# A change to a kernel

A Trainium2 kernel in raw Bass. Each change is traced through the code before it is run; then its result is given, and at the end why.

## The inputs

From the reference program:

~~~python
D_MODEL = 1024
BATCH = 1
SEQ = 512
DEPTH = 1
DEC_BATCH = 8
DEC_SEQ = 16
PAST_LEN = 512
CHUNK = 64
D_CONV = 1024
CONV_W = 3
N_RET_HEADS = 4
RET_DK = 256
RET_DV = 512
D_RET_QK = N_RET_HEADS * RET_DK
D_RET_V = N_RET_HEADS * RET_DV
D_FF = 2816
ROPE_BASE = 10000.0
LN_EPS = 1e-5
GN_EPS = 1e-6
ALPHA = (2 * DEPTH) ** 0.25
BETA = (8 * DEPTH) ** -0.25
SPLITS = (D_CONV, D_CONV, D_CONV, D_RET_QK, D_RET_QK, D_RET_V, D_RET_V, D_MODEL, D_MODEL)
D_IN = sum(SPLITS)
kernel_name = "hybrid_shortconv_retention_macaron_deepnorm_step"
_drawn_inputs = setup_inputs
def setup_inputs(seed: int = 0) -> dict:
    key = jax.random.key(seed)
    ks = jax.random.split(key, 24)
    f32 = jnp.float32
    def nrm(k, shape, scale):
        return jax.random.normal(k, shape, f32) * scale
    def gain(k):
        return 1.0 + nrm(k, (DEPTH, D_MODEL), 0.02)
    def bias(k):
        return nrm(k, (DEPTH, D_MODEL), 0.02)
    col_scale = jnp.concatenate([
        jnp.full((n,), BETA if i in (2, 5) else 1.0, f32) for i, n in enumerate(SPLITS)])
    return {
        "x_prompt": nrm(ks[0], (BATCH, SEQ, D_MODEL), 1.0),
        "x_sample": nrm(ks[1], (DEC_BATCH, DEC_SEQ, D_MODEL), 1.0),
        "cache_conv": nrm(ks[2], (DEPTH, DEC_BATCH, CONV_W - 1, D_CONV), 1.0),
        "state_ret": nrm(ks[3], (DEPTH, DEC_BATCH, N_RET_HEADS, RET_DK, RET_DV), 1.0),
        "ln1_g": gain(ks[4]),
        "ln1_b": bias(ks[5]),
        "ffn1_w_up": nrm(ks[6], (DEPTH, D_MODEL, 2 * D_FF), D_MODEL ** -0.5),
        "ffn1_w_down": nrm(ks[7], (DEPTH, D_FF, D_MODEL), BETA * D_FF ** -0.5),
        "w_in": nrm(ks[8], (DEPTH, D_MODEL, D_IN), D_MODEL ** -0.5) * col_scale,
        "conv_w": nrm(ks[9], (DEPTH, CONV_W, D_CONV), CONV_W ** -0.5),
        "w_conv_br": nrm(ks[10], (DEPTH, D_CONV, D_MODEL), BETA * D_CONV ** -0.5),
        "w_ret_br": nrm(ks[11], (DEPTH, D_RET_V, D_MODEL), BETA * D_RET_V ** -0.5),
        "w_out": nrm(ks[12], (DEPTH, D_MODEL, D_MODEL), BETA * D_MODEL ** -0.5),
        "ln2_g": gain(ks[13]),
        "ln2_b": bias(ks[14]),
        "ffn2_w_up": nrm(ks[15], (DEPTH, D_MODEL, 2 * D_FF), D_MODEL ** -0.5),
        "ffn2_w_down": nrm(ks[16], (DEPTH, D_FF, D_MODEL), BETA * D_FF ** -0.5),
        "ln3_g": gain(ks[17]),
        "ln3_b": bias(ks[18]),
    }
def setup_inputs(seed=0):
    import zlib
    import numpy as np
    out = dict(_drawn_inputs(seed))
    spreads = {}
    factors = {'ln2_g': 2.717, 'ln2_b': 2.836, 'ln3_g': 2.875, 'ln3_b': 2.903}
    for name, (base, spread) in spreads.items():
        noise = np.random.default_rng([zlib.crc32(name.encode()), seed]).standard_normal(out[name].shape)
        drawn = base * np.exp(spread * noise) if base else spread * noise
        out[name] = __import__('jax').numpy.asarray(drawn.astype(out[name].dtype))
    for name, factor in factors.items():
        out[name] = (out[name] * factor).astype(out[name].dtype)
    return out
~~~

## The kernel

This version passes the check below. Parts that the changes do not touch are left out, as marked.

~~~python
from contextlib import ExitStack
import concourse.bass as bass
import numpy as np
from concourse import mybir
D = 1024
NP, NS_, TS = 512, 8, 16
NT = NP + NS_ * TS
TT = NT // 128
PT = NP // 128
HALF = NT // 2
KT = D // 128
D_FF = 2816
FT = D_FF // 128
PAIRS = 10
GROUPS = (2, 4, 4, 4, 4, 4)
H, DK, DV = 4, 256, 512
PAST_LEN = 512
ALPHA = 2.0 ** 0.25
LN_EPS, GN_EPS = 1e-5, 1e-6
ROPE_BASE = 10000.0
EARLY = 3
FIRST_UNITS = 3
FIRST_HI = 4
IDLE_START, IDLE_TILE, IDLE_UNITS, IDLE_LATE = 24, 16, 16, 16
LEAD = 1
X_PIECES = [(half, range(k, k + 2)) for half in range(2) for k in range(0, KT, 2)]
NSPL = 3
FFN_CHUNKS = 4 + FT
QUADS = 2 * PAIRS
NQRAW = 2
HEAD_CHUNKS = 12
GATE_UNITS = 6
CHUNKS = 2 * FFN_CHUNKS + GATE_UNITS + KT + H * HEAD_CHUNKS + KT
HEAD_BANKS = 72
PROJECTIONS = [(what, j) for j, gates in enumerate((("gc1", "gr1"), ("gc2", "gr2"), ("gc3",), ()))
               for what in ("cc", "ch", "q", "k") + gates + ("cb",)]
QUAD_COUNT = (QUADS, len(PROJECTIONS), QUADS)
QUAD_START = (0, QUADS, QUADS + len(PROJECTIONS))
QUAD_GROUP = (4, len(PROJECTIONS), 4)
PROJ = QUAD_START[1]
PROJ_BANKS = 2 * 4 + 3 * QUADS + 2 * TT * len(GROUPS) + 2 * TT + 2 * 4
HEADS_BANKS = PROJ_BANKS + 3 * len(PROJECTIONS) + 1 + 2 * 2 + 2 * KT
def stage_of(n):
    return sum(n >= at for at in QUAD_START[1:])
def local(n):
    return n - QUAD_START[stage_of(n)]
def ffn_index(n):
    return n if n < QUADS else n - len(PROJECTIONS)
def banks_of(n):
    return 4 if n == QUAD_START[2] - 1 else 3
def is_gate(q):
    return PROJECTIONS[q][0][0] == "g"
def is_spilled(q):
    return PROJECTIONS[q][0] in ("q", "k") or is_gate(q)
def spills(q, parity):
    return sum(is_spilled(p) for p in range(parity, q, 2))
def gates_made(q):
    return 4 + sum(is_gate(p) for p in range(q + 1))
GATES = gates_made(len(PROJECTIONS) - 1) + 2
HT_S, HT_M, HT_Q, HT_K, HT_G, HT_W = 0, 512, 640, 768, 773, 776
class Count:
    def __init__(self, at=0):
        self.at = at
    def __call__(self, more=0):
        return self.at + more
    def past(self, n):
        return self.at >= n
    def add(self, k=1):
        self.at += k
A11, S12, A12, S3, A22, S4 = range(6)
SLOT = {A11: 0, S12: 1, A12: 3, S3: 4, A22: 5, S4: 6}
# ... lines 72 to 85 left out
PLACE = [{item: n for n, item in enumerate(operand_order(stage))} for stage in range(3)]
# ... lines 87 to 99 left out
LINK = [{item: n for n, item in enumerate(chain_order(stage))} for stage in range(3)]
def starts_group(n):
    return local(n) % QUAD_GROUP[stage_of(n)] == 0
def ends_group(n):
    return local(n) % QUAD_GROUP[stage_of(n)] == QUAD_GROUP[stage_of(n)] - 1
def ends_stage_at(n, more):
    return local(n) + more >= QUAD_COUNT[stage_of(n)]
def chained(n, product):
    stage = stage_of(n)
    return 4 * QUAD_START[stage] + LINK[stage][local(n), product] + 1
def operand(n, what):
    stage = stage_of(n)
    return 6 * QUAD_START[stage] + PLACE[stage][local(n), what] + 1
def transposed_bank(b, t, q):
    n = 2 * (t - EARLY) + q
    return b if t < EARLY else (b + 5 + n) % 8
def bank_roles(b):
    return (0, 6, 7) if b == 6 else (b, (b + 1) % 8, (b + 2) % 8)
def build_layer(nc, a):
    f32, f32r = mybir.dt.float32, mybir.dt.float32r
    ALU, ACT = mybir.AluOpType, mybir.ActivationFunctionType
    ctx = ExitStack()
    with ctx:
        def sb(name, shape, dt=f32):
            return ctx.enter_context(nc.sbuf_tensor(name, shape, dt))
        def sem(name):
            return ctx.enter_context(nc.semaphore(name))
# ... lines 127 to 149 left out
            def __init__(self, at=slab):
                self.at = at
            def take(self, name, shape, dt=f32):
                at = self.at
                self.at += -(-4 * int(np.prod(shape[1:])) // 32) * 32
                assert self.at <= end, (name, self.at, end)
                return nc.alloc_sbuf_tensor_at(name, shape, dt, offset=at)
        fm = Region()
        lng, lnb = fm.take("lng", [128, D]), fm.take("lnb", [128, D])
        after_ln = fm.at
        fz = Region(slab)
        sig, h32 = fz.take("sig", [128, NT]), fz.take("h32", [128, NT])
        pu = Region(slab).take("pu", [128, 2, 3, HALF])
        qraw = fm.take("qraw", [128, 2 * NQRAW, D])
        wqh, wql = fm.take("wqh", [128, 7, 512], f32r), fm.take("wql", [128, 7, 512], f32r)
        sums_at = fm.at
        th, tl = fm.take("th", [128, 4, 4 * HALF], f32r), fm.take("tl", [128, 4, 4 * HALF], f32r)
        t32 = nc.alloc_sbuf_tensor_at("t32", [128, 4, 4 * HALF], f32, offset=fm.at - 4 * 16 * HALF)
        qs = fm.take("quad_s", [128, 4, 512])
        h_at = fm.at
        hh = fm.take("hh", [128, max(GROUPS), NT], f32r)
        hl = fm.take("hl", [128, max(GROUPS), NT], f32r)
        xin = Region(h_at).take("xin", [128, KT, NT])
        ct = [nc.alloc_sbuf_tensor_at(f"ct{n}", [128, 4, NT], f32, offset=at + 4 * HALF)
              for n, at in enumerate((xh_at, xl_at))]
        def quad_tile(n):
            return ct[n][:, :, 0:HALF]
        pm = Region(h_at)
        ccbuf, cy = pm.take("ccbuf", [128, 4, HALF]), pm.take("cy", [128, 4, HALF])
        ctp = [pm.take(f"ctp{n}", [128, 4, HALF]) for n in range(2)]
        def result_tile(q):
            return ccbuf if PROJECTIONS[q][0] == "cc" else ctp[q % 2]
        hm = Region()
        cos, sin = hm.take("cos", [128, NT]), hm.take("sin", [128, NT])
        ht = hm.take("ht", [128, HT_W])
        state = hm.take("state", [128, 4, 2 * DV])
        og_at = hm.at
        qh, ql = hm.take("qh", [128, 2, NT], f32r), hm.take("ql", [128, 2, NT], f32r)
        kh, kl = hm.take("kh", [128, 2, NT], f32r), hm.take("kl", [128, 2, NT], f32r)
        om = Region(og_at)
        ogh, ogl = om.take("ogh", [128, 4, NT], f32r), om.take("ogl", [128, 4, NT], f32r)
        qx = hm.take("qx", [128, 2, 144])
        gate_r = Region(xh_at).take("gate_r", [128, KT, NT])
        mix = Region(xl_at).take("mix", [128, KT, NT])
        vh, vl = hm.take("vh", [128, PT, DV], f32r), hm.take("vl", [128, PT, DV], f32r)
        vs = hm.take("vs", [128, DV])
        on5 = Region(hm.at).take("on5", [128, DV])
        kd = hm.take("kd", [128, 2, DK])
        knh, knl = hm.take("knh", [128, PT, DK], f32r), hm.take("knl", [128, PT, DK], f32r)
        vp, kp = hm.take("vp", [128, 4, DV], f32r), hm.take("kp", [128, 4, DK], f32r)
        km = hm.take("km", [128, 4, DK], f32r)
        SC0 = [0, 512, 896, 1152, 1280]
        rot_at = hm.at
        ogt = Region(hm.at).take("ogt", [128, 1280])
        sc = hm.take("sc", [128, 1424])
        rot = Region(rot_at).take("rot", [128, 2, NT])
        on = Region(hm.at).take("on", [128, 5, DV])
        qkr = Region(hm.at)
        q_raw, k_raw = qkr.take("q_raw", [128, 2, NT]), qkr.take("k_raw", [128, 2, NT])
        sch, scl = hm.take("sch", [128, 1280], f32r), hm.take("scl", [128, 1280], f32r)
        rope = Region(hm.at).take("rope", [128, 2, NT])
        sk = Region(hm.at)
        k4 = [sk.take(n, [128, DK], f32r) for n in ("k4h", "k4l")]
        sv = Region(hm.at + 2 * 4 * NT)
        v4 = [sv.take(n, [128, DV], f32r) for n in ("v4h", "v4l")]
        sg = hm.take("sg", [128, 4, NT])
        sp = hm.take("sp", [128, 2, DV])
        z_kept = Region(sums_at).take("z_kept", [128, TT, D])
        cm = Region(sums_at)
        zh, zl = cm.take("zh", [128, KT, NT], f32r), cm.take("zl", [128, KT, NT], f32r)
        ps = ctx.enter_context(nc.psum_tensor("ps", [128, 8, 512], f32))
        raw_loaded = [sem(f"raw_loaded{i}") for i in range(NSPL)]
        hi_loaded = [sem(f"hi_loaded{i}") for i in range(NSPL)]
        chunk_split = sem("chunk_split")
        first_hi, first_low = sem("first_hi"), sem("first_low")
        quad_loaded = [sem(f"quad_loaded{i}") for i in range(2 * NQRAW)]
        pool_sums, dve_sums = sem("pool_sums"), sem("dve_sums")
        quad_hi, quad_ready = sem("quad_hi"), sem("quad_ready")
        chain_full, chain_copied = sem("chain_full"), sem("chain_copied")
        y_full = sem("y_full")
        c22_made, quad_summed = sem("c22_made"), sem("quad_summed")
        sig_made, h_summed, h_hi = sem("sig_made"), sem("h_summed"), sem("h_hi")
        t_summed, t_hi, t_ready = sem("t_summed"), sem("t_hi"), sem("t_ready")
        chunk_used = sem("chunk_used")
        psum_full, psum_free = sem("psum_full"), sem("psum_free")
        x_in = [sem(f"x_in{n}") for n in range(len(X_PIECES))]
        consts_in, z_in, ln_in, table_in, rope_in, cache_in = (
            sem(n) for n in ("consts_in", "z_in", "ln_in", "table_in", "rope_in", "cache_in"))
        gate_made, gates_saved = sem("gate_made"), sem("gates_saved")
        spilled = [sem(f"spilled{i}") for i in range(2)]
        last_gates_saved, mix_saved = sem("last_gates_saved"), sem("mix_saved")
        gate_c_in = [sem(f"gate_c_in{i}") for i in range(KT // 2)]
        conv_made, conv_hi = sem("conv_made"), sem("conv_hi")
        qk_in = sem("qk_in")
        gate_r_in, mix_in = ([sem(f"{name}{i}") for i in range(KT // 2)] for name in ("gate_r_in", "mix_in"))
        merged_sum, merged_hi, merged_ready = sem("merged_sum"), sem("merged_hi"), sem("merged_ready")
        dve_step = sem("dve_step")
        act_done = sem("act_done")
        x_ready = sem("x_ready")
        h_ready = sem("h_ready")
        plain_summed = sem("plain_summed")
        x_kept, x_low = sem("x_kept"), sem("x_low")
        z_ready = sem("z_ready")
        root_asked = sem("root_asked")
        head_ready = sem("head_ready")
        packed = sem("packed")
        keys_masked = sem("keys_masked")
        conv_ready = sem("conv_ready")
        state_in = [sem(f"state_in{i}") for i in range(4)]
        state_out = [sem(f"state_out{i}") for i in range(4)]
        z_saved, y_out, conv_out, sp_out = sem("z_saved"), sem("y_out"), sem("conv_out"), sem("sp_out")
        ones_made = sem("ones_made")
        block = ctx.enter_context(nc.Block())
        def cols(k, w, of):
            return of[:, k * w:(k + 1) * w]
        def quad_source(n, what):
            if what in (S12, S3, S4):
                return qs[:, 0:2, :] if what == S12 else qs[:, 2 if what == S3 else 3, :]
            r = qraw[:, 2 * (n % NQRAW) + (what != A11), :]
            return r[:, 512:1024] if what == A22 else r[:, 0:512]
        def quad_slot(of, what):
            at = SLOT[what]
            return of[:, at:at + 2, :] if what == S12 else of[:, at, :]
        def by_tile(v):
            return v.rearrange("p m (h c) -> p (m h) c", h=2)
        def tiles_of(v):
            return v[:, :, :].rearrange("p (m h) c -> p m (h c)", h=2)
        def four(v):
            return v.rearrange("p (a b) -> p a b", a=4)
        def pair(b):
            return ps[:, b:b + 2, 0:HALF]
        def two(v):
            return v.rearrange("p (a b) -> p a b", a=2)
        def one(v):
            return v.rearrange("p o k -> p (o k)")
        def gated_parts(n):
            dp, pt = (n // 2, n % 2) if n < 4 else (n - 4, None)
            dvs = slice(2 * dp, 2 * dp + 2)
            if n < 4:
                def part(t):
                    return t[:, dvs, 256 * pt:256 * pt + 256].rearrange("p k (t r) -> p t k r", t=2)
                tmp = ogt[:, 512 * pt:512 * pt + 512].rearrange("p (t k r) -> p t k r", t=2, k=2)
                return part(ogh), part(ogl), tmp, part(sg)
            at = 1024 if n == 4 else 0
            return (ogh[:, dvs, NP:NT], ogl[:, dvs, NP:NT],
                    ogt[:, at:at + 256].rearrange("p (k r) -> p k r", k=2), sg[:, dvs, NP:NT])
        U_V, U_SC, U_G, U_O0, U_OP, U_G2 = 0, 10, 14, 18, 19, 23
        U_O1, U_S1A, U_G3, U_T, U_SP, U_OUT, U_S1B, U_S0 = 25, 26, 30, 32, 38, 40, 44, 64
        SKIPPED = U_S0 - U_S1B - 4 - (2 * KT - 4)
        assert U_S0 + 8 == HEAD_BANKS
        @block.sync
        def _(sync):
            ck, qk = Count(), Count()
            def load(n):
                for _ in range(n):
                    c = ck.at
                    if c >= NSPL:
                        sync.wait_ge(chunk_used, c - NSPL + 1)
                    sync.dma_start(raw[:, c % NSPL, :], a["weights"][c]).then_inc(raw_loaded[c % NSPL], 16)
                    ck.add()
            def load_quad(stage):
                n = qk.at
                if n == QUAD_START[stage] + QUAD_COUNT[stage] + (NQRAW if stage == 0 else 0):
                    return
                for part, what in ((0, S3), (1, A22)):
                    slot = 2 * (n % NQRAW) + part
                    if n >= NQRAW:
                        sync.wait_ge(quad_ready, operand(n - NQRAW, what))
                    sync.dma_start(qraw[:, slot, :], a["quads"][2 * n + part]).then_inc(quad_loaded[slot], 16)
                qk.add()
            def load_x(n):
                half, ks = X_PIECES[n]
                c, f = slice(half * HALF, (half + 1) * HALF), slice(ks[0], ks[-1] + 1)
                sync.dma_start(xin[:, f, c], a["x_T"][:, f, c]).then_inc(x_in[n], 16)
            def ffn(k):
                if k == 0:
                    load_x(0)
                load(1)
                if k == 0:
                    load_x(2)
                    load_x(4)
                    load_x(6)
                load(2)
                if k == 1:
                    sync.wait_ge(merged_ready, KT)
                    for slot in range(4):
                        sync.wait_ge(state_out[slot], 32 * H)
                load_quad(2 * k)
                load_quad(2 * k)
                load(3)
                for g in range(1, len(GROUPS)):
                    load(2)
                    load_quad(2 * k)
                    load(1)
                    for _ in range(3):
                        load_quad(2 * k)
                    load(1)
            def spill(q):
                if not is_spilled(q):
                    return
                what, j = PROJECTIONS[q]
                if is_gate(q):
# ... lines 352 to 358 left out
            def projections():
                load(6)
                load_quad(1)
                load(1)
                sync.wait_ge(gate_made, 4)
                sync.dma_start(a["gate_c"][:, 0:2, :], yr[:, 0:2, :]).then_inc(gates_saved, 16)
                sync.dma_start(a["gate_r"][:, 0:2, :], yr[:, 2:4, :]).then_inc(gates_saved, 16)
                for q in range(1, len(PROJECTIONS)):
                    load_quad(1)
                    spill(q - 1)
                load(1)
                sync.wait_ge(conv_ready, KT)
                sync.wait_ge(gates_saved, 32)
                for p in range(2):
                    sync.wait_ge(spilled[p], 16 * spills(len(PROJECTIONS), p))
                for m in range(0, KT, 2):
                    sync.dma_start(yr[:, m:m + 2, :], a["gate_c"][:, m:m + 2, :]).then_inc(gate_c_in[m // 2], 16)
                load(1)
                sync.wait_ge(gate_made, GATES)
                sync.dma_start(a["gate_r"][:, 6:8, :], tiles_of(ccbuf)).then_inc(last_gates_saved, 16)
                load(KT - 3)
# ... lines 380 to 429 left out
            def ffn(k):
                if k == 1:
                    high(ck(3))
                    pool.wait_ge(z_ready, TT + EARLY)
                    low()
                    low()
                    low()
                sums(2 * k)
                if k == 1:
                    low()
                high(ck(2))
                low()
                low()
                sums(2 * k)
                for g in range(1, len(GROUPS)):
                    high(ck(3))
                    for _ in range(3):
                        sums(2 * k)
                        low()
                    sums(2 * k)
                    low()
            def projections():
                sums(1)
                high(ck(3))
                pool.wait_ge(z_ready, EARLY)
                low()
                low()
                low()
                low()
                sums(1)
                for _ in range(3):
                    sums(1)
                    low()
                for _ in range(len(PROJECTIONS) - 5):
                    sums(1)
# ... lines 465 to 499 left out
            def idle_products(n, b):
                for _ in range(n):
                    mm(ps[:, b, 0:HALF], ones[:, 0:128], ones[:, :], True, True)
# ... lines 503 to 669 left out
            def ffn(first):
                if not first:
                    first_units()
                if first:
                    pe.wait_ge(ones_made, 1)
                    idle_products(IDLE_START, 0)
                for u in range(0 if first else FIRST_UNITS, 4):
                    unit_of_chunk(x_wait=x_piece if first and u == 0 else None)
                n = 0 if first else QUAD_START[2]
                for g, tiles in enumerate(GROUPS):
                    led = None
                    if g:
                        for q in range(4):
                            led = quad(n)
                            n += 1
                    h0 = hr.at
                    if g == 0:
                        first_down()
                    elif g < len(GROUPS) - 1:
                        for half in range(2):
                            natural(tiles // 2, hh, hl, lambda k: pe.wait_ge(h_ready, h0 + k + 1),
                                    led=None if half else led)
                    else:
                        last_down(led, h0)
                    hr.add(tiles)
# ... lines 695 to 718 left out
            def begin_stage():
                to_T(range(EARLY))
                bk.add(2 * (TT - EARLY))
# ... lines 722 to 750 left out
            def head_wait():
                hd.add()
                pe.wait_ge(head_ready, hd())
# ... lines 754 to 839 left out
            def projections():
                first_units()
                for _ in range(4 - FIRST_UNITS):
                    unit_of_chunk()
                assert bk.at == PROJ_BANKS
                for q in range(len(PROJECTIONS)):
                    quad(PROJ + q)
                for _ in range(2):
                    unit_of_chunk()
                unit_of_chunk(zh, zl, lambda half, k: pe.wait_ge(conv_ready, k + 1))
                for _ in range(KT - 1):
                    unit_of_chunk(zh, zl)
# ... lines 852 to 864 left out
        def _(act):
            bk, root, ad, sn, hi, kept = (Count() for _ in range(6))
            roles, merged = {}, {}
            def result(ins):
                ad.add()
                ins.then_inc(act_done, 1)
            def copy(out, in_, **kw):
                return nc.scalar.activation(out, in_, ACT.Copy, **kw)
# ... lines 873 to 877 left out
            def ln_load(k):
                act.dma_start(lng[:, :], a[f"ln{k}_g"].to_broadcast([128, D])).then_inc(ln_in, 16)
                act.dma_start(lnb[:, :], a[f"ln{k}_b"].to_broadcast([128, D])).then_inc(ln_in, 16)
# ... lines 881 to 891 left out
            def chain_copy(n, product, out, **kw):
                act.wait_ge(chain_full, chained(n, product))
                copy(out, ps[:, roles[n][0], 0:HALF], **kw).then_inc(chain_copied, 1)
            def first_copy(n):
                chain_copy(n, P1, pu[:, n % 2, 0, :])
            def plain_hi(n):
                act.wait_ge(plain_summed, n + 1)
                result(copy(hh[:, n % 2, :], h32[:, :]))
# ... lines 900 to 903 left out
            def window(ffn):
                x_hi_parts(2 * ffn)
                if ffn == 0:
                    first_hi_part(3)
                    act.dma_start(z[:, 0:PT, :], a["x_prompt"].rearrange("(t p) d -> p t d", p=128)).then_inc(z_in, 16)
                    act.dma_start(z[:, PT, :], a["x_sample"]).then_inc(z_in, 16)
                n = QUAD_START[2 * ffn]
                b = full(2)
# ... lines 912 to 977 left out
            def ffn(k):
                window(k)
                for g in range(1, len(GROUPS)):
                    for q in range(4):
                        quad(QUAD_START[2 * k] + 4 * (g - 1) + q)
                    bk.add(2 * TT)
# ... lines 984 to 987 left out
            def z_save(t0, t1):
                act.wait_ge(z_ready, t1)
                act.dma_start(a["z_scratch"][:, t0:t1, :], z[:, t0:t1, :]).then_inc(z_saved, 16)
            def roots_and_to_T(saved):
                roots(0, EARLY)
# ... lines 993 to 1016 left out
            def first_hi_part(c, part=slice(0, D)):
                act.wait_ge(raw_loaded[c % NSPL], 16 * (c // NSPL + 1))
                copy(wh[:, c % NSPL, part], raw[:, c % NSPL, part]).then_inc(first_hi, 1)
# ... lines 1020 to 1032 left out
            def dram_state(t, group, slot, i):
                return a[t][4 * group + slot, bass.ds(i, 1)].rearrange("o (k p) e -> p (o k) e", p=128)
            def state_load(i, group):
                for slot in range(4):
                    act.dma_start(state[:, slot, :].rearrange("p (k e) -> p k e", k=2),
                                  dram_state("state_ret", group, slot, i)).then_inc(state_in[slot], 16)
            def table_load(i):
                act.dma_start(ht[:, :], one(a["tables"][bass.ds(i, 1)].rearrange("o p k -> p o k"))
                              ).then_inc(table_in, 16)
            def qk_load(i):
                for n, raw_tile in enumerate((q_raw, k_raw)):
                    act.dma_start(raw_tile[:, :, :], a["qk"][i, n]).then_inc(qk_in, 16)
            def unit_gate(out):
                b = full(2)
                nc.scalar.activation(two(out), pair(b), ACT.Sigmoid).then_inc(gate_made, 1)
            def projections():
                x_hi_parts(1)
                for what in (A11, S12):
                    quad_hi_part(PROJ, what)
                act.wait_ge(z_saved, 32)
                unit_gate(yr[:, 0, :])
                unit_gate(yr[:, 1, :])
                for what in (A12, S3, A22, S4):
                    quad_hi_part(PROJ, what)
                unit_gate(yr[:, 2, :])
                unit_gate(yr[:, 3, :])
                for q in range(len(PROJECTIONS)):
                    quad(PROJ + q)
                for k in range(KT):
                    act.wait_ge(conv_made, k // 2 + 1)
                    copy(zh[:, k, :], yr[:, k, :]).then_inc(conv_hi, 1)
                for m in range(2):
                    unit_gate(tiles_of(ccbuf)[:, m, :])
                for m in range(0, KT, 2):
                    bk.add(4)
                    act.wait_ge(psum_free, bk())
                    act.dma_start(a["mix"][:, m:m + 2, :], yr[:, m:m + 2, :]).then_inc(mix_saved, 16)
                    if m == 0:
                        act.dma_start(cos[:, :], a["cos"]).then_inc(rope_in, 16)
                        act.dma_start(sin[:, :], a["sin"]).then_inc(rope_in, 16)
                        table_load(0)
                        act.wait_ge(last_gates_saved, 16)
                        for p in range(2):
                            act.wait_ge(spilled[p], 16 * spills(len(PROJECTIONS), p))
                        qk_load(0)
                        state_load(0, 0)
                        act.dma_start(a["conv_state"], cout[:, :, :, :]).then_inc(conv_out, 16)
            def merge_hi(ms):
                for m in ms:
                    act.wait_ge(merged_sum, m + 1)
                    copy(xh[:, m, :], yr[:, m, :]).then_inc(merged_hi, 1)
            def pack(i, out, parts):
                for n, part in enumerate(parts):
                    for g in range(4):
                        copy(out[32 * n:32 * n + 32, g, :], part[32 * g:32 * g + 32, :].bitcast(f32)
                             ).then_inc(packed, 1)
            def masked_keys(group):
                for bb in range(4):
                    st = 4 * group + bb
                    copy(km[:, bb, :], kp[:, st // 2, :].bitcast(f32),
                         scale=odd_even[:, st % 2:st % 2 + 1]).then_inc(keys_masked, 1)
            def state_store(i, group, slots, use):
                for n, slot in enumerate(slots):
                    act.wait_ge(psum_free, bk(use + 2 * n + 2 - bk.at))
                    act.dma_start(dram_state("ret_sample", group, slot, i),
                                  state[:, slot, :].rearrange("p (k e) -> p k e", k=2)
                                  ).then_inc(state_out[slot], 16)
            def head(i):
                u0 = bk.at
                if i:
                    act.wait_ge(psum_free, bk())
                    table_load(i)
                    for slot in range(4):
                        act.wait_ge(state_out[slot], i * 32)
                    state_load(i, 0)
                bk.add(U_V)
                for t in range(TT):
                    b = full()
                    result(copy(vh[:, t, :] if t < PT else v4[0][:, :], ps[:, b, :]))
                result(copy(vs[:, :], ps[:, b, :]))
                act.wait_ge(table_in, i * 16 + 16)
                for t in range(TT):
                    b = full()
                    if t >= 2:
                        act.wait_ge(psum_free, bk(-2))
                    result(copy(kd[:, t % 2, :], ps[:, b, 0:DK], scale=ht[:, HT_K + t:HT_K + t + 1]))
                act.wait_ge(psum_free, bk())
                pack(i, vp, (v4[0], v4[1], v4[0]))
                pack(i, kp, (k4[0], k4[0], k4[1]))
                act.wait_ge(packed, i * 24 + 24)
                masked_keys(1)
                bk.add(U_G - U_SC)
                def gate(u):
                    b = full(2)
                    result(nc.scalar.activation(two(sg[:, u, :]), pair(b), ACT.Sigmoid))
                gate(0)
                gate(1)
                full()
                state_load(i, 1)
                roots(0, 5)
                bk.add(U_G2 - U_OP)
                gate(2)
                roots(5, 6)
                bk.add(U_G3 - U_O1)
                for half in range(2):
                    act.wait_ge(psum_full, bk(1 + half))
                    result(nc.scalar.activation(cols(half, HALF, sg[:, 3, :]), ps[:, bk.at % 8 + half, 0:HALF],
                                                ACT.Sigmoid))
                bk.add(2)
                state_store(i, 1, (0, 1), u0 + U_S1A)
                for n in range(6):
                    act.wait_ge(psum_free, bk(1))
                    hi, _, tmp, _ = gated_parts(n)
                    result(copy(hi, tmp))
                    bk.add(1)
                act.wait_ge(psum_free, bk(U_OUT - U_SP))
                act.dma_start(a["ret_prompt"][bass.ds(i, 1)].rearrange("o (k p) e -> p (o k) e", p=128),
                              sp[:, :, :]).then_inc(sp_out, 16)
                if i < H - 1:
                    qk_load(i + 1)
                act.wait_ge(psum_full, bk(U_S1B + 4 - U_SP))
                masked_keys(0)
                state_store(i, 1, (2, 3), u0 + U_S1B)
                for slot in range(4):
                    act.wait_ge(state_out[slot], i * 32 + 16)
                state_load(i, 0)
                if i == H - 1:
                    act.dma_start(z_kept[:, :, :], a["z_scratch"]).then_inc(z_in, 16)
                    merge_hi(range(5))
                state_store(i, 0, range(4), u0 + U_S0)
                bk.add(u0 + HEAD_BANKS - bk.at)
            projections()
            for i in range(H):
                head(i)
            merge_hi(range(5, KT))
            act.wait_ge(psum_free, bk())
            ln_load(2)
            act.wait_ge(sp_out, 16 * H)
            bk.add(2 * TT)
            roots_and_to_T(False)
            act.wait_ge(z_ready, 2 * TT)
            ffn(1)
            ln_load(3)
            roots(0, EARLY)
            roots(EARLY, TT)
            for t in range(TT):
                act.wait_ge(z_ready, 2 * TT + t + 1)
                dst = a["y_prompt"][t * 128:(t + 1) * 128, :] if t < PT else a["y_sample"]
                act.dma_start(dst, z[:, t, :]).then_inc(y_out, 16)
            act.wait_ge(y_out, 16 * TT)
            act.wait_ge(conv_out, 16)
            act.wait_ge(sp_out, 16 * H)
            for slot in range(4):
                act.wait_ge(state_out[slot], 32 * H)
        @block.vector
        def _(dve):
            bk, ad, st, hr, zr, root, lo = (Count() for _ in range(7))
            V = nc.vector
            def step(ins):
                st.add()
                ins.then_inc(dve_step, 1)
            def after():
                dve.wait_ge(dve_step, st())
            def full(n=1):
                b = bk.at % 8
                bk.add(n)
                dve.wait_ge(psum_full, bk())
                return b
            def act_result(n=1):
                ad.add(n)
                dve.wait_ge(act_done, ad())
            def tt(out, x, y, op):
                return V.tensor_tensor(out, x, y, op)
            def split(hi, lo, x):
                step(V.tensor_copy(hi, x))
                after()
                return tt(lo, x, hi.bitcast(f32), ALU.subtract)
            def quad_lo_part(n, what):
                lo.add()
                assert lo.at == operand(n, what)
                dve.wait_ge(quad_hi, lo())
                tt(quad_slot(wql, what), quad_source(n, what), quad_slot(wqh, what).bitcast(f32),
                   ALU.subtract).then_inc(quad_ready, 1)
            def second_sum(n):
                dve.wait_ge(pool_sums, 2 * n + 1)
                if n:
                    dve.wait_ge(quad_ready, operand(n - 1, S12))
                tt(qs[:, 1, :], qs[:, 0, :], quad_source(n, A11), ALU.add).then_inc(dve_sums, 1)
            def fourth_sum(n):
                dve.wait_ge(dve_sums, 2 * n + 1)
                if n:
                    dve.wait_ge(quad_ready, operand(n - 1, S4))
                tt(qs[:, 3, :], qs[:, 1, :], quad_source(n, A12), ALU.add).then_inc(dve_sums, 1)
            def x_sums(stage):
                dve.wait_ge(psum_free, bk())
                b11, b12 = xin[:, 0:4, 0:HALF], xin[:, 0:4, HALF:NT]
                b21, b22 = xin[:, 4:8, 0:HALF], xin[:, 4:8, HALF:NT]
                n1, n2, t3, t4 = (four(t32[:, j, :]) for j in range(4))
                t0 = 4 * stage
                tt(n1, b11, b12, ALU.subtract).then_inc(t_summed, 1)
                tt(t3, b22, b12, ALU.subtract).then_inc(t_summed, 1)
                dve.wait_ge(t_summed, t0 + 1)
                V.scalar_tensor_tensor(out=n2, in0=n1, scalar=-1.0, in1=b22, op0=ALU.mult,
                                       op1=ALU.subtract).then_inc(t_summed, 1)
                dve.wait_ge(t_summed, t0 + 3)
                V.scalar_tensor_tensor(out=t4, in0=n2, scalar=-1.0, in1=b21, op0=ALU.mult,
                                       op1=ALU.subtract).then_inc(t_summed, 1)
            def x_lo_parts(stage):
                dve.wait_ge(t_summed, 4 * stage + 4)
                for j, t in enumerate((0, 2, 1, 3)):
                    dve.wait_ge(t_hi, 4 * stage + j + 1)
                    tt(tl[:, t, :], t32[:, t, :], th[:, t, :].bitcast(f32), ALU.subtract).then_inc(t_ready, 1)
            def plain_tile(u):
                act_result()
                b = full(2)
                s = two(sig[:, :])
                tt(s, pair(b), s, ALU.mult).then_inc(psum_free, 2)
                dve.wait_ge(psum_free, bk())
                b = full(2)
                tt(two(h32[:, :]), pair(b), s, ALU.mult).then_inc(psum_free, 2)
                dve.wait_ge(psum_free, bk())
                V.memset(mv[:, TT, 0:1], 0.0).then_inc(plain_summed, 1)
                act_result()
                tt(hl[:, u, :], h32[:, :], hh[:, u, :].bitcast(f32), ALU.subtract).then_inc(h_ready, 1)
            def h_lo_part(n):
                m = ffn_index(n)
                at = 2 * (m // 2 % 2)
                h = hh[:, at:at + 2, :]
                dve.wait_ge(h_hi, m // 2 + 1)
                tt(by_tile(hl[:, at:at + 2, :]), quad_tile(1), by_tile(h.bitcast(f32)),
                   ALU.subtract).then_inc(h_ready, 2)
            def tile(v, m):
                return tiles_of(v)[:, m, :]
            def conv_weight(n, c):
                return convw[:, n, c:c + 1]
# ... lines 1268 to 1278 left out
                def seqs(v, m):
                    return tile(v, m)[:, NP:NT].rearrange("p (s r) -> p s r", s=NS_)
# ... lines 1281 to 1361 left out
            def banks_freed(n):
                bk.add(n)
                V.memset(mv[:, TT, 0:1], 0.0).then_inc(psum_free, n)
            def projections():
                n = PROJ
                x_sums(1)
                second_sum(n)
                fourth_sum(n)
                x_lo_parts(1)
                for what in (A11, S12, A12):
                    quad_lo_part(n, what)
                dve.wait_ge(gate_made, 2)
                banks_freed(4)
                for what in (S3, A22, S4):
                    quad_lo_part(n, what)
                second_sum(n + 1)
                fourth_sum(n + 1)
                dve.wait_ge(gate_made, 4)
                banks_freed(4)
                dve.wait_ge(cache_in, 32)
                for q in range(len(PROJECTIONS)):
                    quad(n + q)
                after_projection(len(PROJECTIONS) - 1)
                for k in range(KT):
                    dve.wait_ge(conv_hi, k + 1)
                    tt(zl[:, k, :], yr[:, k, :], zh[:, k, :].bitcast(f32), ALU.subtract).then_inc(conv_ready, 1)
                dve.wait_ge(gate_made, GATES)
                banks_freed(4)
                for m in range(KT):
                    if m % 2 == 0:
                        dve.wait_ge(gate_c_in[m // 2], 16)
                    b = full(2)
                    tt(two(yr[:, m, :]), pair(b), two(yr[:, m, :]), ALU.mult).then_inc(psum_free, 2)
            def ffn(k):
                n = QUAD_START[2 * k]
                x_sums(2 * k)
                second_sum(n)
                fourth_sum(n)
                if k == 0:
                    first_low_part(3, 5)
                plain_tile(0)
                x_lo_parts(2 * k)
                quad_lo_part(n, A11)
                quad_lo_part(n, S12)
                plain_tile(1)
                for what in (A12, S3, A22, S4):
                    quad_lo_part(n, what)
                second_sum(n + 1)
                fourth_sum(n + 1)
                hr.add(2)
                dve.wait_ge(z_in, 32)
                down(0.5 / ALPHA, 0)
                down(0.5 / ALPHA, 1)
                for g in range(1, len(GROUPS)):
                    for q in range(4):
                        quad(n)
                        n += 1
                    if g < len(GROUPS) - 1:
                        down(0.5 / ALPHA, 0)
                        down(0.5 / ALPHA, 1)
            def down(scale, half, tiles=range(TT), residual=z):
                for t in tiles:
                    b = full()
                    zt = cols(half, 512, z[:, t, :])
                    V.scalar_tensor_tensor(out=zt, in0=ps[:, b, :], scalar=scale, in1=cols(half, 512, residual[:, t, :]),
                                           op0=ALU.mult, op1=ALU.add).then_inc(psum_free, 1)
                dve.wait_ge(psum_free, bk())
# ... lines 1429 to 1443 left out
            def moments(half, tiles):
                for t in tiles:
                    step(V.bn_stats(stats[:, t, 6 * half:6 * half + 6], cols(half, 512, z[:, t, :])))
            def inv_deviation(tiles):
# ... lines 1448 to 1450 left out
                after()
                inv_root(tiles[0], tiles[-1] + 1, LN_EPS / ALPHA ** 2)
            def scale_and_shift(tiles):
                for t in tiles:
# ... lines 1455 to 1459 left out
            def end_stage(k, scale, transpose=True, after_ffn=True):
                early, late = range(EARLY), range(EARLY, TT)
                if not after_ffn:
                    moments(0, range(TT))
                else:
                    for t in early:
                        down(scale, 0, [t])
                        moments(0, [t])
                residual = z if after_ffn else z_kept
                for t in early:
                    down(scale, 1, [t], residual)
                    moments(1, [t])
                inv_deviation(early)
                dve.wait_ge(ln_in, 32 * k)
                scale_and_shift(early[:2])
                if after_ffn:
                    down(scale, 0, late)
                scale_and_shift(early[2:])
                if transpose:
                    bk.add(len(late))
                    to_T(early)
                    bk.add(-len(late) - 2 * EARLY)
                down(scale, 1, late, residual)
                if transpose:
                    bk.add(2 * EARLY)
                    transposed_freed(k, early)
                if after_ffn:
                    moments(0, late)
                moments(1, late)
                inv_deviation(late)
                scale_and_shift(late)
                if transpose:
                    to_T(late)
                    transposed_freed(k, late)
# ... lines 1494 to 1519 left out
            ffn(0)
            end_stage(1, 0.5 / ALPHA)
            projections()
            step(V.memset(qx[:, :, 128:144], 0.0))
# ... lines 1524 to 1537 left out
            def rotate_query(i):
                dve.wait_ge(qk_in, 32 * (i + 1))
                rotate(q_raw)
# ... lines 1541 to 1603 left out
                V.memset(rt[:, 3, 0:1], 0.0)
                for c in range(5):
                    step(V.bn_aggr(mv[:, c, :], stats[:, c, 0:6]))
                after()
                inv_root(0, 5, GN_EPS)
                for c in range(5):
                    normalise(banks[c], c, on[:, c, :])
                gate(2)
                b = full()
                step(V.bn_stats(stats[:, 5, 0:6], ps[:, b, :]))
                after()
                V.memset(rt[:, 3, 5:6], 0.0)
                step(V.bn_aggr(mv[:, 5, :], stats[:, 5, 0:6]))
                after()
                inv_root(5, 6, GN_EPS)
                normalise(b, 5, on5[:, :])
                def new_state(slots, loads):
                    for slot in slots:
                        dve.wait_ge(state_in[slot], i * 48 + 16 * loads)
                        for d in range(2):
                            b = full()
                            s = cols(d, DV, state[:, slot, :])
                            V.scalar_tensor_tensor(out=s, in0=s, scalar=ht[:, HT_G:HT_G + 1], in1=ps[:, b, :],
                                                   op0=ALU.mult, op1=ALU.add).then_inc(psum_free, 1)
                new_state((0, 1), 2)
                for half in range(2):
                    act_result()
                    s, b = cols(half, HALF, sg[:, 3, :]), full()
                    tt(s, ps[:, b, 0:HALF], s, ALU.mult).then_inc(psum_free, 1)
                dve.wait_ge(psum_free, bk())
                gated(0)
                gated(1)
                gated_lo(0)
                after()
                gated(2)
                gated_lo(1)
                after()
                gated(3)
                gated_lo(2)
                gated(4)
                gated_lo(3)
                signal_head()
                gated(5)
                gated_lo(4)
                gated_lo(5)
                signal_head()
                if i:
                    dve.wait_ge(sp_out, i * 16)
                for d in range(2):
                    b = full()
                    V.tensor_copy(sp[:, d, :], ps[:, b, :]).then_inc(psum_free, 1)
                def branch(m, skipped=0):
                    b = full(2)
                    if i:
                        ins = tt(two(yr[:, m, :]), pair(b), two(yr[:, m, :]), ALU.add)
                    else:
                        ins = V.tensor_copy(two(yr[:, m, :]), pair(b))
                    ins.then_inc(psum_free, 2 + skipped)
                    bk.add(skipped)
                    added[m] = bk()
                def merge(m):
                    if m % 2 == 0:
                        dve.wait_ge(gate_r_in[m // 2], 16)
                        dve.wait_ge(mix_in[m // 2], 16)
                    dve.wait_ge(psum_free, added[m])
                    step(tt(yr[:, m, :], yr[:, m, :], gate_r[:, m, :], ALU.mult))
                    after()
                    tt(yr[:, m, :], yr[:, m, :], mix[:, m, :], ALU.add).then_inc(merged_sum, 1)
                def merge_lo(m):
                    dve.wait_ge(merged_hi, m + 1)
                    tt(xl[:, m, :], yr[:, m, :], xh[:, m, :].bitcast(f32), ALU.subtract).then_inc(merged_ready, 1)
                added = {}
                if i == 0:
                    dve.wait_ge(mix_saved, 16 * 4)
                branch(0)
                branch(1)
                new_state((2, 3), 2)
                if i < H - 1:
                    for m in range(2, KT):
                        branch(m, SKIPPED if m == KT - 1 else 0)
                        if m == 4:
                            rotate_query(i + 1)
                    new_state(range(4), 3)
                    return
                for m in range(2, 6):
                    branch(m)
                    merge(m - 2)
                branch(6)
                merge(4)
                branch(KT - 1, SKIPPED)
                merge_lo(0)
                new_state(range(4), 3)
                for m in range(1, 4):
                    merge_lo(m)
                for m in range(5, KT):
                    merge(m)
                    merge_lo(m - 1)
                merge_lo(KT - 1)
            for i in range(H):
                head(i)
            dve.wait_ge(z_in, 48)
            down(1.0 / ALPHA, 0, residual=z_kept)
            end_stage(2, 1.0 / ALPHA, after_ffn=False)
            ffn(1)
            end_stage(3, 0.5 / ALPHA, transpose=False)
def decay_tables():
    f = np.float32
    lg = np.log(f(1.0) - f(2.0) ** (f(-5.0) - np.arange(H, dtype=f))).astype(f)
    k = np.arange(128)
    t = np.zeros((H, 128, HT_W), f)
    scale = f(DK ** -0.5)
    for h in range(H):
        diff = np.arange(NP)[None, :] - k[:, None]
        t[h, :, HT_S:HT_S + NP] = np.where(diff >= 0, np.exp(lg[h] * np.maximum(diff, 0).astype(f)), 0) * scale
        diff = k[None, :] - k[:, None]
        inside = (diff >= 0) & (k[None, :] // TS == k[:, None] // TS)
        t[h, :, HT_M:HT_M + 128] = np.where(inside, np.exp(lg[h] * np.maximum(diff, 0).astype(f)), 0) * scale
        t[h, :, HT_Q:HT_Q + 128] = np.exp(lg[h] * (k % TS + 1).astype(f))[None, :]
        for tile in range(PT):
            t[h, :, HT_K + tile] = np.exp(lg[h] * (NP - 1 - (tile * 128 + k)).astype(f)) * scale
        t[h, :, HT_K + PT] = np.exp(lg[h] * (TS - 1 - k % TS).astype(f)) * scale
        t[h, :, HT_G] = np.exp(lg[h] * f(TS))
    return t
def rope_tables():
    f = np.float32
    half = DK // 2
    inv = (f(ROPE_BASE) ** (-np.arange(half, dtype=f) / f(half))).astype(f)
    pos = np.concatenate([np.arange(NP), np.tile(PAST_LEN + np.arange(TS), NS_)]).astype(f)
    ang = (inv[:, None] * pos[None, :]).astype(f)
    return np.cos(ang).astype(f), np.sin(ang).astype(f)
IN_AT = dict(zip(("cb", "cc", "ch", "q", "k", "v", "g", "gc", "gr"),
                 (int(c) for c in np.cumsum([0, D, D, D, H * DK, H * DK, H * DV, H * DV, D]))))
def quad_chunks(ffn1_up, w_in, ffn2_up):
    out = []
    ffn_columns = [c for p in range(1, PAIRS + 1) for c in (2 * p * 128, 2 * p * 128 + D_FF)]
    columns = [IN_AT[what[0:2]] + 256 * (int(what[2]) if what[0] == "g" else j) for what, j in PROJECTIONS]
    for w, cs in ((ffn1_up, ffn_columns), (w_in, columns), (ffn2_up, ffn_columns)):
        for c in cs:
            for rows in (slice(0, D // 2), slice(D // 2, D)):
                blocks = [w[rows, c + m * 128:c + (m + 1) * 128].reshape(4, 128, 128) for m in range(2)]
                out.append(np.stack(blocks).transpose(2, 0, 1, 3).reshape(128, D))
    return np.stack(out)
def weight_chunks(ffn1_up, ffn1_down, w_in, w_conv, w_ret, w_out, ffn2_up, ffn2_down):
    out = []
    def tiled(w, cols):
        return w.reshape(-1, 128, cols).transpose(1, 0, 2).reshape(128, -1)
    def t_unit(w, c):
        out.append(tiled(w[:, c:c + 128], 128))
    def natural(w, c, k0, k1):
        for k in range(k0, k1, 2):
            out.append(tiled(w[k * 128:(k + 2) * 128, c:c + 512], 512))
    def ffn(up, down):
        f0 = 0
        for tiles in GROUPS:
            for f in range(2 if f0 == 0 else 0):
                t_unit(up, f * 128)
                t_unit(up, D_FF + f * 128)
            if f0 + tiles < FT:
                for half in range(2):
                    natural(down, half * 512, f0, f0 + tiles)
            else:
                for f in (f0, f0 + 2):
                    for half in range(2):
                        natural(down, half * 512, f, f + 2)
            f0 += tiles
    ffn(ffn1_up, ffn1_down)
    for first, units in (("gc", (0, 1)), ("gr", (0, 1, 6, 7))):
        for u in units:
            t_unit(w_in, IN_AT[first] + u * 128)
    for j in range(KT):
        t_unit(w_conv, j * 128)
    for h in range(H):
        natural(w_in, IN_AT["v"] + h * DV, 0, KT)
        for u in range(4):
            t_unit(w_in, IN_AT["g"] + h * DV + u * 128)
        for m in range(4):
            out.append(tiled(w_ret[h * DV:(h + 1) * DV, m * 256:(m + 1) * 256], 256))
    for half in range(2):
        natural(w_out, half * 512, 0, KT)
    ffn(ffn2_up, ffn2_down)
    return np.stack(out)
def kernel(x_prompt, x_sample, cache_conv, state_ret, ln1_g, ln1_b, ffn1_w_up, ffn1_w_down, w_in, conv_w,
           w_conv_br, w_ret_br, w_out, ln2_g, ln2_b, ffn2_w_up, ffn2_w_down, ln3_g, ln3_b):
    import concourse.bacc as bacc
    from concourse.bass_utils import run_bass_kernel_spmd
    def arr(v):
        return np.ascontiguousarray(np.asarray(v))
    xp, xs = arr(x_prompt)[0], arr(x_sample).reshape(NS_ * TS, D)
    x = np.concatenate([xp, xs])
    cos, sin = rope_tables()
    ins = {
        "x_T": x.T.reshape(KT, 128, NT).transpose(1, 0, 2),
        "x_prompt": xp,
        "x_sample": xs,
        "state_ret": arr(state_ret)[0],
        "cache": arr(cache_conv)[0].reshape(NS_, 2, KT, 128).transpose(3, 2, 0, 1),
        "conv_w": arr(conv_w)[0].reshape(3, KT, 128).transpose(2, 0, 1),
        "weights": weight_chunks(*(arr(w)[0] for w in (ffn1_w_up, ffn1_w_down, w_in, w_conv_br, w_ret_br,
                                                       w_out, ffn2_w_up, ffn2_w_down))),
        "quads": quad_chunks(*(arr(w)[0] for w in (ffn1_w_up, w_in, ffn2_w_up))),
        "ln1_g": arr(ln1_g), "ln1_b": arr(ln1_b), "ln2_g": arr(ln2_g), "ln2_b": arr(ln2_b),
        "ln3_g": arr(ln3_g), "ln3_b": arr(ln3_b),
# ... lines 1806 to 1817 left out
    args = {k[3:]: nc.dram_tensor(k, v.shape, mybir.dt.float32, kind="ExternalInput").ap() for k, v in ins.items()}
    args |= {k: nc.dram_tensor(f"out_{k}", s, mybir.dt.float32, kind="ExternalOutput").ap() for k, s in outs.items()}
    args["z_scratch"] = nc.dram_tensor("z_scratch", (128, TT, D), mybir.dt.float32, kind="Internal").ap()
    for name, shape in (("qk", (H, 2, 128, 2, NT)), ("gate_c", (128, KT, NT)), ("gate_r", (128, KT, NT)),
                        ("mix", (128, KT, NT))):
        args[name] = nc.dram_tensor(f"{name}_scratch", shape, mybir.dt.float32, kind="Internal").ap()
# ... lines 1824 to 1830 left out
~~~

## The check

Each version is built for the chip and then run in the instruction-level simulator with its race detector on. The run must end, and the outputs must be finite and agree with the reference within bounds. A version can fail by a data race, a semaphore race, a deadlock, NaN or inf, wrong values, a read of memory that it has not written, or a refusal by the build. The simulator fills memory that was never written with NaN and refuses most reads of bytes that still belong to an earlier tile.

## Change 1, to the kernel above

~~~diff
--- before.py
+++ after.py
@@ -1157,14 +1157,16 @@
                     act.wait_ge(state_out[slot], i * 32 + 16)
                 state_load(i, 0)
                 if i == H - 1:
-                    act.dma_start(z_kept[:, :, :], a["z_scratch"]).then_inc(z_in, 16)
                     merge_hi(range(5))
                 state_store(i, 0, range(4), u0 + U_S0)
                 bk.add(u0 + HEAD_BANKS - bk.at)
             projections()
             for i in range(H):
                 head(i)
-            merge_hi(range(5, KT))
+            for t in range(TT):
+                act.dma_start(z_kept[:, t, :], a["z_scratch"][:, t, :]).then_inc(z_in, 16)
+                if 0 < t < KT - 4:
+                    merge_hi([4 + t])
             act.wait_ge(psum_free, bk())
             ln_load(2)
             act.wait_ge(sp_out, 16 * H)
@@ -1701,8 +1703,9 @@
                 merge_lo(KT - 1)
             for i in range(H):
                 head(i)
-            dve.wait_ge(z_in, 48)
-            down(1.0 / ALPHA, 0, residual=z_kept)
+            for t in range(TT):
+                dve.wait_ge(z_in, 32 + 16 * (t + 1))
+                down(1.0 / ALPHA, 0, [t], z_kept)
             end_stage(2, 1.0 / ALPHA, after_ffn=False)
             ffn(1)
             end_stage(3, 0.5 / ALPHA, transpose=False)
~~~

### Trace

1. The diff, hunk by hunk.
 - ACT `head(H-1)`: the single DMA of `z_scratch` into `z_kept[:, :, :]` (+16 on `z_in`) is removed before `merge_hi(range(5))`.
 - ACT after the heads: `merge_hi(range(5, KT))` becomes a loop over `TT` = 5 tiles. Each trip issues a DMA into `z_kept[:, t, :]` with +16 on `z_in`. Trips 1 to 3 also call `merge_hi([4 + t])`.
 - DVE after the heads: one wait for 48 and one `down` over all tiles become five waits, `32 + 16 * (t + 1)`, each followed by `down` on tile t, half 0, with residual `z_kept`.

2. Does the merge loop still cover every m? `KT` = 8, so the condition is `0 < t < 4`. Trip 0 calls nothing, trips 1, 2, 3 give m = 5, 6, 7, and trip 4 calls nothing. With `range(5)` earlier, m runs 0 to 7 in order, and `merged_hi` reaches 8.

3. Can the move form a cycle? In the last head DVE runs `new_state(range(4), 3)`, `merge_lo` 1 to 3, then `merge(5)`, `merge_lo(4)`, `merge(6)`, `merge_lo(5)`. `merge_lo(4)` needs `merged_hi` 5, which `merge_hi(range(5))` supplies before the state stores. `merge_lo(5)` needs 6, from trip 1, which waits on `merged_sum` 6, set by `merge(5)`. The stores wait on `psum_free` from `new_state`, which precedes these merges on DVE. No cycle is added.

4. Who owns the bytes of `z_kept`? It starts at `sums_at` and takes 5 * 1024 * 4 = 20480 bytes per partition, inside the region that the head tiles used. The DMAs now leave ACT after everything the old one followed, plus the `psum_free` waits in `state_store(i, 0, range(4), ...)`. The new point is later on the same queue, so each wait that guarded the old write still comes before the new ones. The next writer is `x_sums(2)` on DVE through `t32`, which comes after the last residual read and its `psum_free` wait.

5. Are source and shapes sound? `z_scratch` is `(128, TT, D)`, and the slice `[:, t, :]` is 128 by 1024 on both sides. It was written by `z_save`, and ACT waits for `z_saved` 32 in `projections()` long before. The five slices are disjoint in SBUF.

6. Do the PSUM banks still match? Old `down` took five banks by `full()` and ended with `dve.wait_ge(psum_free, bk())`. The new one takes one bank per call, five in all, in the same t order, with a wait after each. `bk` advances by 5 either way, and PE produces the banks without needing DVE to hold any back. Only speed changes.

7. What values does `z_in` pass through? `window(0)` issues two DMAs, and `ffn(0)` on DVE waits for their sum, 32, before `down`. The printed code then adds five times 16: targets are 48, 64, 80, 96 and 112. The last target is the full total.

8. Can a middle target be met by the wrong DMA? Between the DMA of trip 0 and that of trip 1 stands nothing. Between trips 1 and 2, 2 and 3, and 3 and 4 stands only `merge_hi([4 + t])`, which waits on `merged_sum` and says nothing of `z_in`. ACT never waits on `z_in` there, and no wait ties DMA t + 1 to DVE's wait for tile t. So up to five DMAs are in flight on one semaphore.

9. Run the first trip. DVE wants 48. Each DMA has outermost size 128, so 16 engines each post +1 separately. Tile 0 may have 15 of its increments in while one engine of tile 1 posts its own: 32 + 15 + 1 = 48, and DVE reads `z_kept[:, 0, :]` with one engine's partitions not landed. The Trainium skill's page on DMA states this case: two DMAs in flight sharing one semaphore let a wait pass before the first has landed, and completion is not FIFO per issuing engine. The middle trip is alike: 80 can be reached with increments of tile 3 in place of tile 2's. Only 112 needs every increment.

10. Does another wait cover the early tiles? DVE reaches the loop after `merge_lo(7)`, which orders it after ACT's issue of the first four DMAs, not after their completion. `full()` waits on PE's banks, and the printed lines give PE no wait on `z_in`. The four middle waits stay unguarded.

11. Weighing: merges, cycle, bytes and banks close. The waits for 48 to 96 can be met by increments of different DMAs, on the program as written whatever the timing, and a detector that follows increments should report it at the wait. The unordered read of `z_kept` is a consequence and comes after that wait. The forecast is a semaphore race.

Verdict before the run: it fails with a semaphore race (chance of passing: 6 in 100).

### Result

The version failed with a semaphore race.

~~~text
SemaphoreRace: DVE (I-19340) waits for semaphore $140 z_in >= 48, which can be met by Activation (I-15929) (incremented it to 48) and also by Activation (I-15939) (incremented it to 112): on hardware the wait may pass after either.
~~~

## Trying a fix

Steps 8 and 9 found this. The message's DVE wait for 48 is tile 0's; Activation I-15929 raises z_in to 48, and I-15939, raising it to 112, is tile 4's DMA. Each in-flight tile needs its own semaphore, which also mends the waits for 64 to 96.

~~~diff
--- before.py
+++ after.py
@@ -260,4 +260,5 @@
         z_saved, y_out, conv_out, sp_out = sem("z_saved"), sem("y_out"), sem("conv_out"), sem("sp_out")
         ones_made = sem("ones_made")
+        z_kept_in = [sem(f"z_kept_in{t}") for t in range(TT)]
         block = ctx.enter_context(nc.Block())
         def cols(k, w, of):
@@ -1165,5 +1166,5 @@
                 head(i)
             for t in range(TT):
-                act.dma_start(z_kept[:, t, :], a["z_scratch"][:, t, :]).then_inc(z_in, 16)
+                act.dma_start(z_kept[:, t, :], a["z_scratch"][:, t, :]).then_inc(z_kept_in[t], 16)
                 if 0 < t < KT - 4:
                     merge_hi([4 + t])
@@ -1705,5 +1706,5 @@
                 head(i)
             for t in range(TT):
-                dve.wait_ge(z_in, 32 + 16 * (t + 1))
+                dve.wait_ge(z_kept_in[t], 16)
                 down(1.0 / ALPHA, 0, [t], z_kept)
             end_stage(2, 1.0 / ALPHA, after_ffn=False)
~~~

Each of the five semaphores receives one DMA's 16 increments, so a wait for 16 means that its tile has landed. z_in stops at 32, which the printed wait in ffn, run twice, accepts. The risks are five more semaphores within the limit, a left-out wait on z_in above 32, and a byte conflict hidden by the first fault. The old guards still precede the DMAs on ACT's queue, so all three look small. Chance of passing: 90 in 100.

The patched version passed the check.

The run confirms that one semaphore per tile removes the reported race and that no second fault in the simulator stood behind it; the patched version was not run on a chip. The patch cures the fault and gives up neither the five DMAs nor the five waits, at the price of five semaphores. The new declaration, increment and wait work as one and were tested together. The run raised nothing against leaving `z_in` at 32.

## Why change 1 failed

The rule, from the message and the detector's settled behaviour, is that a DMA's increment which a `>=` wait on DMA increments does not count must be ordered after the wait or after the increments that it counted. The later DMAs are ordered after neither. The passing kernel had one DMA after the first 32, so 48 was its full total and no uncounted increment existed.

A chip could be harmed too: `down` could add old bytes, by the case of the Trainium skill's DMA page that step 9 cites. Not run on a chip.

The trace in hindsight. The forecast was right: steps 8 and 9 decided it, and steps 7 and 10 hold with them.

Step 4 is false in "The next writer is `x_sums(2)` on DVE through `t32`". `z_kept` takes 20480 bytes from `sums_at`, exactly the bytes of `th` (4 * 4 * 320 * 4 = 20480). `t32` begins 4 * 16 * 320 = 20480 bytes below the end of `tl`, so it lies on `tl`. The later writer of `th` is likely in left-out lines. The patched version keeps the late placement and passes, so the simulator raised no fault there. The pass also bears out the merge order and the bank count of steps 3 and 6 for the simulator.

To carry over. When several increments share a semaphore, as when one DMA is split into several, check for each wait for a partial count whether every increment that it does not count is ordered after the wait or after the increments that it counts. Where these are DMAs' increments and one is ordered after neither, that wait races. Waiting for a total that counts every such increment, or giving each DMA its own semaphore, removes the race.
